# A change to a kernel

A Trainium2 kernel in Tile. Each change is traced through the code before it is run; then its result is given, and at the end why.

## The inputs

From the reference program:

~~~python
D_MODEL = 1024
BATCH = 1
SEQ = 2048
DEPTH = 1
CTX_LEN = 256
GRID_W = 64
M_HEADS = 4
M_DK = 128
M_DV = 128
M_QK = M_HEADS * M_DK
M_WIDTH = M_HEADS * M_DV
M_CHUNK = 128
CONV_K = 3
G_HEADS = 4
G_DK = 64
G_DV = 128
G_QK = G_HEADS * G_DK
G_WIDTH = G_HEADS * G_DV
G_RANK = 16
G_TAU = 16.0
G_CHUNK = 64
MIX_WIDTH = M_WIDTH + G_WIDTH
IN_COLS = 2 * M_QK + 2 * M_WIDTH + 4 * M_HEADS + 2 * G_QK + 2 * G_WIDTH + 2 * G_RANK
D_FF = ((8 * D_MODEL // 3 + 255) // 256) * 256
EPS = 1e-6
NEG = -1e30
kernel_name = "hymba_mlstm_gla_prefix_block"
_drawn_inputs = setup_inputs
def setup_inputs(seed: int = 0) -> dict:
    key = jax.random.key(seed)
    ks = jax.random.split(key, 24)
    f32 = jnp.float32
    D = D_MODEL
    def nrm(k, shape, s):
        return s * jax.random.normal(k, shape, f32)
    fb = jnp.linspace(3.0, 6.0, M_HEADS, dtype=f32)
    zb = jnp.zeros((M_HEADS,), f32)
    m_gate_base = jnp.concatenate([zb, fb, zb, fb])
    return {
        "x": nrm(ks[0], (BATCH, SEQ, D), 1.0),
        "c": nrm(ks[1], (BATCH, D), 1.0),
        "ctx": nrm(ks[2], (BATCH, CTX_LEN, D), 1.0),
        "c_ctx": nrm(ks[3], (D,), 1.0),
        "w_ada": nrm(ks[4], (DEPTH, D, 6 * D), 0.5 * D ** -0.5),
        "b_ada": nrm(ks[5], (DEPTH, 6 * D), 0.01),
        "g_mix": 1.0 + nrm(ks[6], (DEPTH, D), 0.02),
        "w_in": nrm(ks[7], (DEPTH, D, IN_COLS), D ** -0.5),
        "conv_w": nrm(ks[8], (DEPTH, CONV_K, CONV_K, 2 * M_QK), 1.0 / CONV_K),
        "m_gate_b": m_gate_base + nrm(ks[9], (DEPTH, 4 * M_HEADS), 0.1),
        "m_norm_g": 1.0 + nrm(ks[10], (DEPTH, M_WIDTH), 0.02),
        "g_gate_w": nrm(ks[11], (DEPTH, 2, G_RANK, G_QK), G_RANK ** -0.5),
        "g_gate_b": nrm(ks[12], (DEPTH, 2, G_QK), 0.01),
        "g_norm_g": 1.0 + nrm(ks[13], (DEPTH, G_WIDTH), 0.02),
        "w_out": nrm(ks[14], (DEPTH, MIX_WIDTH, D), MIX_WIDTH ** -0.5),
        "g_ffn": 1.0 + nrm(ks[15], (DEPTH, D), 0.02),
        "w_gu": nrm(ks[16], (DEPTH, D, 2 * D_FF), D ** -0.5),
        "w_down": nrm(ks[17], (DEPTH, D_FF, D), D_FF ** -0.5),
        "g_final": 1.0 + nrm(ks[18], (D,), 0.02),
    }
def setup_inputs(seed=0):
    import zlib
    import numpy as np
    out = dict(_drawn_inputs(seed))
    spreads = {}
    factors = {'ctx': 4.968,
     'c_ctx': 5.06,
     'b_ada': 4.703,
     'g_mix': 8.0,
     'm_norm_g': 64.0,
     'g_gate_w': 2.753,
     'g_gate_b': 64.0,
     'g_norm_g': 8.0,
     'g_ffn': 8.0,
     'g_final': 8.153,
     'conv_w': 5.372}
    for name, (base, spread) in spreads.items():
        noise = np.random.default_rng([zlib.crc32(name.encode()), seed]).standard_normal(out[name].shape)
        drawn = base * np.exp(spread * noise) if base else spread * noise
        out[name] = __import__('jax').numpy.asarray(drawn.astype(out[name].dtype))
    for name, factor in factors.items():
        out[name] = (out[name] * factor).astype(out[name].dtype)
    return out
~~~

## The kernel

This version passes the check below. Parts that the changes do not touch are left out, as marked.

~~~python
import math
from contextlib import ExitStack
import numpy as np
import concourse.bass as bass
import concourse.tile as tile
from concourse import mybir
from concourse._compat import with_exitstack
F32 = mybir.dt.float32
F32R = mybir.dt.float32r
U8 = mybir.dt.uint8
AF = mybir.ActivationFunctionType
ALU = mybir.AluOpType
P = 128
D = 1024
KT = 8
T = 2048
TCX = 256
NB = 4
BT = 512
NH = 4
DFF = 2816
FT = 22
FPARTS = [2, 4, 4, 4, 4, 4]
NEG = -1e30
EPS = 1e-6
DKS = 128.0 ** -0.5
LEVELS = [64, 32, 16, 8, 4, 2, 1]
RATE1 = 2
RATE2 = 1
C_BADA, C_GMIX, C_GFFN, C_GFIN, C_MN, C_GN, C_CONV, C_GGB, C_MGB, C_C, NPC = (
    0, 48, 56, 64, 72, 76, 80, 152, 156, 157, 173)
def unit_cols():
    r = np.arange
    u = {}
    for h in range(NH):
        u["q", h] = r(h * 128, h * 128 + 128)
        u["k", h] = r(512 + h * 128, 512 + h * 128 + 128)
        u["v", h] = r(1024 + h * 128, 1024 + h * 128 + 128)
        u["o", h] = r(1536 + h * 128, 1536 + h * 128 + 128)
        u["kq", h] = np.concatenate([r(2320 + h * 64, 2320 + h * 64 + 64), r(2064 + h * 64, 2064 + h * 64 + 64)])
        u["gv", h] = r(2576 + h * 128, 2576 + h * 128 + 128)
        u["gr", h] = r(3088 + h * 128, 3088 + h * 128 + 128)
    return u
UNIT_KEYS = [(n, h) for n in ("q", "k", "v", "o", "kq", "gv", "gr") for h in range(NH)]
UIDX = {k: i for i, k in enumerate(UNIT_KEYS)}
GATE_COLS = np.concatenate([np.arange(3600, 3632), np.arange(2048, 2052), np.arange(2056, 2060),
                            np.arange(2052, 2056), np.arange(2060, 2064)])
def pack(i):
    def units(w, cols):
        return np.ascontiguousarray(w[:, cols].reshape(KT, P, len(cols)).transpose(1, 0, 2))
    w_in = i["w_in"][0]
    uc = unit_cols()
    o = {}
    o["xT"] = i["x"][0].reshape(NB, BT, KT, P).transpose(0, 2, 3, 1)
    o["ctxT"] = i["ctx"][0].reshape(TCX, KT, P).transpose(1, 2, 0)
    o["win"] = np.stack([units(w_in, uc[k]) for k in UNIT_KEYS])
    o["wgate"] = units(w_in, GATE_COLS)
    o["wada0"] = i["w_ada"][0][:, :2 * D].reshape(KT, P, 2 * D)
    o["wada"] = np.stack([units(i["w_ada"][0], np.arange(u * P, u * P + P)) for u in range(16, 48)])
# ... lines 60 to 63 left out
    for n in FPARTS:
        blk = i["w_down"][0][f0 * P:(f0 + n) * P].reshape(n, P, KT, P)
        blk = blk.transpose(1, 2, 0, 3).reshape(P, n, KT, P).transpose(1, 0, 2, 3)
        wd.append(blk)
        f0 += n
    o["wdown"] = np.concatenate(wd)
    pc = np.zeros((P, NPC), np.float32)
    def col(c0, v):
        pc[:, c0:c0 + v.size // P] = v.reshape(-1, P).T
    col(C_BADA, i["b_ada"][0])
    col(C_GMIX, i["g_mix"][0])
# ... lines 75 to 78 left out
    cw = i["conv_w"][0].reshape(9, KT, P)
    pc[:, C_CONV:C_CONV + 72] = cw.transpose(2, 1, 0).reshape(P, 72)
    gb = i["g_gate_b"][0].reshape(2, NH, 64)
    pc[:64, C_GGB:C_GGB + 4] = gb[0].T
    pc[64:, C_GGB:C_GGB + 4] = gb[1].T
    mb = i["m_gate_b"][0]
    pc[32:48, C_MGB] = np.concatenate([mb[0:4], mb[8:12], mb[4:8], mb[12:16]])
    pc[:, C_C:C_C + 16] = np.stack([i["c"][0], i["c_ctx"]]).reshape(2, KT, P).transpose(2, 1, 0).reshape(P, 16)
    o["pc"] = pc
    gw = i["g_gate_w"][0]
    w2 = np.zeros((32, NH, P), np.float32)
    w2[:16, :, :64] = gw[0].reshape(16, NH, 64)
    w2[16:, :, 64:] = gw[1].reshape(16, NH, 64)
    o["w2"] = w2
    s = np.arange(P)
    o["ident"] = np.eye(P, dtype=np.float32)
    mneg = np.zeros((P, 2, P), np.float32)
    mneg[:, 0][s[:, None] > s[None]] = NEG
    mneg[:, 1][s[:, None] < s[None]] = NEG
    o["mneg"] = mneg
    lm = np.zeros((P, len(LEVELS), P), np.float32)
    for li, h in enumerate(LEVELS):
        lm[:, li] = (s[:, None] // h) == (s[None] // h)
    o["lmask"] = lm.reshape(P, len(LEVELS) * P)
    rm = np.ones((P, BT), np.float32)
    rm[:, ::P] = 0
    o["rmask"] = rm
    return {k: np.ascontiguousarray(v) for k, v in o.items()}
IN_SHAPES = dict(
    xT=(NB, KT, P, BT), ctxT=(KT, P, TCX), win=(28, P, KT, P), wgate=(P, KT, 48), wada0=(KT, P, 2 * D), wada=(32, P, KT, P),
    wout=(KT, P, KT, P), wgu=(2 * FT, P, KT, P), wdown=(FT, P, KT, P), pc=(P, NPC), w2=(32, NH, P),
    ident=(P, P), mneg=(P, 2, P), lmask=(P, len(LEVELS) * 128), rmask=(P, BT))
@with_exitstack
def block_kernel(ctx: ExitStack, tc: tile.TileContext, I, out, dbg=None, upto=99):
    nc = tc.nc
    V, G, S, PE = nc.vector, nc.gpsimd, nc.scalar, nc.tensor
    def dma(o, i):
        return nc.sync.dma_start(o, i)
    const = ctx.enter_context(tc.tile_pool(name="const", bufs=1))
    act = ctx.enter_context(tc.tile_pool(name="act", bufs=4))
    wp = ctx.enter_context(tc.tile_pool(name="wp", bufs=2))
    sp = ctx.enter_context(tc.tile_pool(name="sp", bufs=2))
    gen = ctx.enter_context(tc.tile_pool(name="gen", bufs=1))
    sm = ctx.enter_context(tc.tile_pool(name="sm", bufs=6))
    dr = ctx.enter_context(tc.tile_pool(name="dr", bufs=1, space=bass.MemoryType.DRAM))
    pmm = ctx.enter_context(tc.tile_pool(name="pmm", bufs=3, space=bass.MemoryType.PSUM))
    pps = ctx.enter_context(tc.tile_pool(name="pps", bufs=5, space=bass.MemoryType.PSUM))
    early_ctx = ExitStack()
    early = early_ctx.enter_context(tc.tile_pool(name="early", bufs=1))
    def ctile(shape, name, dt=F32, pool=const):
        return pool.tile(shape, dt, name=name)
    def alloc(tag, bufs):
        def f(shape=(P, BT), dt=F32):
            return gen.tile(list(shape), dt, name=tag, tag=tag, bufs=bufs)
        return f
    A_, B_, U_, M_ = alloc("ga", 5), alloc("gb", 5), alloc("gu", 4), alloc("gm", 4)
    def MM():
        return pmm.tile([P, BT], F32, name="mm")
    def PS(shape=(P, BT)):
        return pps.tile(list(shape), F32, name="ps")
    def small(n):
        return sm.tile([P, n], F32, name=f"sm{n}", tag=f"sm{n}")
    def dram(shape, name):
        return dr.tile(list(shape), F32, name=name)
    def loaded(name, shape, dt=F32, pool=const):
        t = ctile(shape, name, dt, pool)
        dma(t, I[name])
        return t
    def tb(b):
        return slice(b * BT, (b + 1) * BT)
    def cs(c):
        return slice(c * P, (c + 1) * P)
    pc = loaded("pc", [P, NPC])
    ident = loaded("ident", [P, P])
    cy = ctile([P, 16], "cy", pool=early)
    ct = ctile([P, 16], "ct", pool=early)
    V.tensor_scalar(cy, pc[:, C_C:C_C + 16], 0.5, None, ALU.mult)
    S.activation(ct, cy, AF.Tanh)
    csl = ctile([P, KT, 32], "csl", pool=early)
    G.memset(csl, 0.0)
    V.scalar_tensor_tensor(csl[:, :, 0:2], ct.rearrange("p (k c) -> p k c", c=2), 1.0,
                           cy.rearrange("p (k c) -> p k c", c=2), ALU.add, ALU.mult)
    cx1 = ctile([P, KT], "cx1")
    V.tensor_copy(cx1, csl[:, :, 0])
    ada = [act.tile([P, 4, 2 * D], F32, name="ada", tag="A") for _ in range(2)]
    for k in range(KT):
        dma(ada[k // 4][:, k % 4], I["wada0"][k])
    mrow = [PS() for _ in range(4)]
    for k in range(KT):
        for q in range(4):
            PE.matmul(mrow[q][0:32], csl[:, k], ada[k // 4][:, k % 4, q * BT:(q + 1) * BT], start=(k == 0), stop=(k == KT - 1))
    mrs = [M_() for _ in range(4)]
    for q in range(4):
        S.copy(mrs[q][0:32], mrow[q][0:32])
    modc = ctile([P, 48, 2], "modc")
    mps = PS()
    for u in range(16):
        PE.matmul(mps[:, 2 * u:2 * u + 2], mrs[u // 4][0:32, cs(u % 4)], ident[0:32, 0:2], start=True, stop=True)
    V.tensor_tensor(modc[:, 0:16], mps[:, 0:32].rearrange("p (u c) -> p u c", c=2),
                    pc[:, C_BADA:C_BADA + 16, None].broadcast_to([P, 16, 2]), ALU.add)
    a1 = ctile([P, 2, KT], "a1")
    b1 = ctile([P, 2, KT], "b1")
    for c in range(2):
        V.scalar_tensor_tensor(a1[:, c], modc[:, 8:16, c], 1.0, pc[:, C_GMIX:C_GMIX + 8], ALU.add, ALU.mult)
        V.tensor_copy(b1[:, c], modc[:, 0:8, c])
    ones = ctile([P, P], "ones")
# ... lines 185 to 187 left out
    convw = ctile([P, 72], "convw")
    V.tensor_scalar(convw, pc[:, C_CONV:C_CONV + 72], 0.5, None, ALU.mult)
    sgn = ctile([P, 1], "sgn")
    G.memset(sgn[0:64], 1.0 / 16)
# ... lines 192 to 195 left out
    ncol = ctile([P, 8], "ncol")
    V.tensor_scalar(ncol, pc[:, C_MN:C_MN + 8], 0.5, None, ALU.mult)
    d_kT = dram([NH, P, T], "d_kT")
    d_qT = dram([NH, P, T], "d_qT")
    d_v = dram([NH, NB, P, 4 * 129], "d_v")
    d_kq = dram([NH, P, T], "d_kq")
    d_gv = dram([NH, NB, P, BT], "d_gv")
    d_bt = dram([NH, P, T], "d_bt")
    d_btc = dram([NH, P, TCX], "d_btc")
    d_o = dram([8, P, T], "d_o")
    d_hn = dram([8, P, T], "d_hn")
    d_cf = dram([NH, P, 16, 129], "d_cf")
    d_cb = dram([NH, P, 16, 129], "d_cb")
    d_s = dram([NH, P, 16, P], "d_s")
    d_cf0 = dram([NH, P, 129], "d_cf0")
    d_s0 = dram([NH, P, P], "d_s0")
    d_zg = dram([16, T], "d_zg")
    d_zgc = dram([16, TCX], "d_zgc")
    d_nm = dram([P, P], "d_nm")
    d_bg = dram([2, P], "d_bg")
    d_mp = dram([2, P], "d_mp")
    def load_w(src, n=P):
        st = sp.tile([P, KT, n], F32, name="st", tag="st")
        dma(st, src)
        w = wp.tile([P, 2, KT, n], F32R, name="w", tag="w")
        S.copy(w[:, 0], st)
        G.tensor_tensor(w[:, 1], st, w[:, 0].bitcast(F32), ALU.subtract)
        return w
    def proj(w, h, n, m=P):
        ps = MM()
        o = ps[0:m, 0:n]
        for k in range(KT):
            PE.matmul(o, w[:, 0, k], h[:, k, 0], start=(k == 0), stop=False)
            PE.matmul(o, w[:, 0, k], h[:, k, 1], start=False, stop=False)
            PE.matmul(o, w[:, 1, k], h[:, k, 0], start=False, stop=(k == KT - 1))
        return o
    def rms_bc(sq_of, n, al):
        acc = al()
        for k in range(KT):
            if k == 0:
                S.activation(acc[:, :n], sq_of(0), AF.Square)
            else:
                t = al()
                S.activation(t[:, :n], sq_of(k), AF.Square)
                V.tensor_tensor(acc[:, :n], acc[:, :n], t[:, :n], ALU.add)
        nj = n // P
        ps = PS()
        for j in range(nj):
            PE.matmul(ps[:, 2 * j:2 * j + 2], acc[:, cs(j)], ones[:, 0:2], start=True, stop=True)
        r = small(4)
        V.tensor_scalar(r[:, :nj], ps[:, 0:2 * nj:2], 1.0 / D, EPS, ALU.mult, ALU.add)
        G.tensor_tensor(r[:, :nj], r[:, :nj], mhalf[:, :nj], ALU.pow)
        dg = al()
        for j in range(nj):
            V.tensor_scalar(dg[:, cs(j)], ident, r[:, j:j + 1], None, ALU.mult)
        bc = PS()
        PE.matmul(bc[:, :n], ones, dg[:, :n], start=True, stop=True)
        return bc
    def norm_mod(xs, n, Ac, Bc, h, al):
        bc = rms_bc(lambda k: xs[k][:, :n], n, al)
        for k in range(KT):
            t = al()
            V.scalar_tensor_tensor(t[:, :n], xs[k][:, :n], Ac[:, k:k + 1], bc[:, :n], ALU.mult, ALU.mult)
            S.activation(h[:, k, 0], t[:, :n], AF.Identity, bias=Bc[:, k:k + 1])
            V.scalar_tensor_tensor(h[:, k, 1], t[:, :n], Bc[:, k:k + 1], h[:, k, 0].bitcast(F32), ALU.add, ALU.subtract)
    hc = act.tile([P, KT, 2, TCX], F32R, name="hc", tag="A")
    cxv = []
    for k in range(4):
        v = U_().rearrange("p (a n) -> p a n", a=2)
        dma(v, I["ctxT"][2 * k:2 * k + 2].rearrange("k p n -> p k n"))
        cxv += [v[:, 0], v[:, 1]]
    norm_mod(cxv, TCX, a1[:, 1], b1[:, 1], hc, B_)
    mneg = loaded("mneg", [P, 2, P])
    lmask = ctile([P, len(LEVELS) * P], "lmask", U8)
    lst = sp.tile([P, KT, P], F32, name="st", tag="st").rearrange("p a b -> p (a b)")[:, :len(LEVELS) * P]
    dma(lst, I["lmask"])
    G.tensor_copy(lmask, lst)
    rmask = loaded("rmask", [P, BT], pool=early)
    w2 = loaded("w2", [32, NH, P], pool=early)
    zr = [ctile([P, 2, 4, 64], f"zr{i}") for i in range(2)]
    for t in zr:
        G.memset(t[0:64, 0], 0.0)
        G.memset(t[64:128, 1], 0.0)
    hT = []
    def make_h(b):
        h = act.tile([P, KT, 2, BT], F32R, name="hT", tag="A")
        xs = []
        for k in range(KT):
            t = A_() if k % 2 else U_()
            dma(t, I["xT"][b, k])
            xs.append(t)
        norm_mod(xs, BT, a1[:, 0], b1[:, 0], h, B_)
        hT.append(h)
    def bt_scan(glr, n, h, al):
        ps = PS()
        PE.matmul(ps[:, :n], w2[:, h], glr, start=True, stop=True)
        t = al()
        bias = pc[:, C_GGB + h:C_GGB + h + 1]
        S.activation(t[:, :n], ps[:, :n], AF.Abs, bias=bias)
        S.activation(t[:, :n], t[:, :n], AF.Exp, scale=-1.0)
        S.activation(t[:, :n], t[:, :n], AF.Ln, bias=1.0)
        m = al()
        V.tensor_scalar(m[:, :n], ps[:, :n], bias, 0.0, ALU.add, ALU.min)
        G.tensor_tensor(m[0:64, :n], m[0:64, :n], t[0:64, :n], ALU.subtract)
        G.tensor_tensor(m[64:128, :n], t[64:128, :n], m[64:128, :n], ALU.subtract)
        bt = al()
        V.tensor_tensor_scan(bt[0:64, :n], rmask[0:64, :n], m[0:64, :n], 0.0, ALU.mult, ALU.add)
        V.tensor_tensor_scan(bt[64:128, :n][:, ::-1], rmask[64:128, :n], m[64:128, :n][:, ::-1], 0.0, ALU.mult, ALU.add)
        return bt
    def to_tok(src, n):
        ps = PS()
        for j in range(n // P):
            PE.transpose(ps[:, cs(j)], src[:, cs(j)], ident)
        return ps
    def silu2(y, t, out_):
        S.activation(t, y, AF.Tanh)
        V.scalar_tensor_tensor(out_, t, 1.0, y, ALU.add, ALU.mult)
    def v_aug(src, n, t):
        ps = to_tok(src, n)
        nch = n // P
        tv = t[:, 0:nch * 129].rearrange("p (c e) -> p c e", e=129)
        S.copy(tv[:, :, 0:P], ps[:, :n].rearrange("p (c e) -> p c e", e=P))
        G.memset(tv[:, :, P:P + 1], 1.0)
        return tv
    def gla_kpp(kk, bt, n):
        nch = n // P
        e = B_()
        ev = e[:, :n].rearrange("p (c t) -> p c t", t=P)
        bv = bt[:, :n].rearrange("p (c t) -> p c t", t=P)
        G.tensor_tensor(ev[0:64], bv[0:64, :, P - 1:P].broadcast_to([64, nch, P]), bv[0:64], ALU.subtract)
        G.tensor_tensor(ev[64:128], bv[64:128], bv[64:128, :, 0:1].broadcast_to([64, nch, P]), ALU.subtract)
        S.activation(e[:, :n], e[:, :n], AF.Exp, scale=1.0 / 16)
        G.tensor_tensor(e[:, :n], e[:, :n], kk[:, :n], ALU.mult)
        dec = small(4)
        S.activation(dec[0:64, :nch], bv[0:64, :, P - 1], AF.Exp, scale=1.0 / 16)
        S.activation(dec[64:128, :nch], bv[64:128, :, 0], AF.Exp, scale=-1.0 / 16)
        ps = to_tok(e, n)
        kt = B_()
        S.copy(kt[:, :n], ps[:, :n])
        return kt, dec
    def logsig(f, n):
        t = B_()
        S.activation(t[:, :n], f[:, :n], AF.Abs)
        S.activation(t[:, :n], t[:, :n], AF.Exp, scale=-1.0)
        S.activation(t[:, :n], t[:, :n], AF.Ln, bias=1.0)
        V.scalar_tensor_tensor(t[:, :n], f[:, :n], 0.0, t[:, :n], ALU.min, ALU.subtract)
        return t
    def scan2(o, i, n, op, init):
        on = ones[:, 0:1].broadcast_to([P, n])
        V.tensor_tensor_scan(o[0:64, :n], on[0:64], i[0:64, :n], init, ALU.mult, op)
        V.tensor_tensor_scan(o[64:128, :n][:, ::-1], on[64:128], i[64:128, :n][:, ::-1], init, ALU.mult, op)
    queue = []
    def run_bg(n):
        while n > 0 and queue:
            try:
                next(queue[0])
                n -= 1
            except StopIteration:
                queue.pop(0)
    def gate_rows(z, n, zrow):
        zs = M_()
        S.copy(zs[0:32, :n], z[0:32])
        S.activation(zs[32:48, :n], z[32:48], AF.Identity, bias=pc[32:48, C_MGB:C_MGB + 1])
        dma(zrow, zs[32:48, :n])
        return zs
    wg = load_w(I["wgate"], 48)
    zs = gate_rows(proj(wg, hc, TCX, 48), TCX, d_zgc)
    for h in range(NH):
        bt = bt_scan(zs[0:32, :TCX], TCX, h, B_)
        dma(d_btc[h], bt[:, :TCX])
    mctx = ctile([P, 1], "mctx")
    wsc = ctile([P, 2, 2, 4], "wsc", pool=early)
    def ctx_gates():
        ic = A_()
        fc = A_()
        G.memset(ic[:, :TCX], 0.0)
        G.memset(fc[:, :TCX], 0.0)
        dma(ic[0:4, :TCX], d_zgc[0:4])
        dma(ic[64:68, :TCX], d_zgc[4:8])
        dma(fc[0:4, :TCX], d_zgc[8:12])
        dma(fc[64:68, :TCX], d_zgc[12:16])
        lf = logsig(fc, TCX)
        bc_ = B_()
        scan2(bc_, lf, TCX, ALU.add, 0.0)
        gcx = B_()
        V.tensor_tensor(gcx[:, :TCX], ic[:, :TCX], bc_[:, :TCX], ALU.subtract)
        gmx = ctile([P, 1], "gmx", pool=early)
        V.tensor_reduce(gmx, gcx[:, :TCX], mybir.AxisListType.X, ALU.max)
        V.tensor_tensor(mctx[0:64], gmx[0:64], bc_[0:64, TCX - 1:TCX], ALU.add)
        V.tensor_tensor(mctx[64:128], gmx[64:128], bc_[64:128, 0:1], ALU.add)
        V.tensor_scalar(gcx[:, :TCX], gcx[:, :TCX], gmx, None, ALU.subtract)
        S.activation(gcx[:, :TCX], gcx[:, :TCX], AF.Exp)
        ps = to_tok(gcx, TCX)
        V.tensor_scalar(wsc, ps[:, :TCX].rearrange("p (a d r) -> p a d r", a=2, d=2)[:, :, :, 0:4], DKS, None, ALU.mult)
    ctx_gates()
    make_h(0)
    def conv_ctx(ps, ci):
        y = M_()
        u = M_()
        S.copy(u[:, :TCX], ps)
        cwc = lambda t: convw[:, ci * 9 + t:ci * 9 + t + 1]
        V.tensor_scalar(y[:, :TCX], u[:, :TCX], cwc(4), None, ALU.mult)
        V.scalar_tensor_tensor(y[:, 1:TCX], u[:, 0:TCX - 1], cwc(3), y[:, 1:TCX], ALU.mult, ALU.add)
        V.scalar_tensor_tensor(y[:, 0:TCX - 1], u[:, 1:TCX], cwc(5), y[:, 0:TCX - 1], ALU.mult, ALU.add)
        silu2(y[:, :TCX], u[:, :TCX], u[:, :TCX])
        return u
    for h in range(NH):
        z = proj(load_w(I["win"][UIDX["gv", h]]), hc, TCX)
        t = M_()
        S.copy(t[:, :TCX], z)
        ps = to_tok(t, TCX)
        gv = A_()
        S.copy(gv[:, :TCX], ps[:, :TCX])
        z = proj(load_w(I["win"][UIDX["kq", h]]), hc, TCX)
        kk = A_()
        S.copy(kk[0:64, :TCX], z[0:64])
        S.copy(kk[64:128, :TCX], z[0:64])
        bt = A_()
        dma(bt[:, :TCX], d_btc[h])
        kt, dec = gla_kpp(kk, bt, TCX)
        ps = PS()
        for a in range(2):
            PE.matmul(ps[:, cs(a)], kt[:, cs(a)], gv[:, cs(a)], start=True, stop=True)
        s0 = B_()
        S.copy(s0[:, 0:256], ps[:, 0:256])
        V.scalar_tensor_tensor(s0[0:64, 256:384], s0[0:64, 0:128], dec[0:64, 1:2], s0[0:64, 128:256], ALU.mult, ALU.add)
        V.scalar_tensor_tensor(s0[64:128, 256:384], s0[64:128, 128:256], dec[64:128, 0:1], s0[64:128, 0:128], ALU.mult, ALU.add)
        dma(d_s0[h], s0[:, 256:384])
        dma(d_s[h, 64:128, 15], s0[64:128, 256:384])
    make_h(1)
    for h in range(NH):
        z = proj(load_w(I["win"][UIDX["v", h]]), hc, TCX)
        t = M_()
        S.copy(t[:, :TCX], z)
        va = v_aug(t, TCX, A_([P, 4 * 129]))
        z = proj(load_w(I["win"][UIDX["k", h]]), hc, TCX)
        kc = conv_ctx(z, 4 + h)
        ps = to_tok(kc, TCX)
        kt = B_()
        S.copy(kt[:, :TCX], ps[:, :TCX])
        ci = U_([P, 2, 129])
        for d in range(2):
            wv = B_([P, 2, 129])
            for a in range(2):
                V.tensor_scalar(wv[:, a], va[:, a], wsc[:, a, d, h:h + 1], None, ALU.mult)
            ps = PS()
            for a in range(2):
                PE.matmul(ps[:, 0:129], kt[:, cs(a)], wv[:, a], start=(a == 0), stop=(a == 1))
            S.copy(ci[:, d], ps[:, 0:129])
        dma(d_cf0[h], ci[:, 0])
        dma(d_cb[h, :, 15], ci[:, 1])
    for b in range(2, NB):
        make_h(b)
    wg = load_w(I["wgate"], 48)
    for b in range(NB):
        zs = gate_rows(proj(wg, hT[b], BT, 48), BT, d_zg[:, tb(b)])
        for h in range(NH):
            bt = bt_scan(zs[0:32], BT, h, B_)
            dma(d_bt[h, :, tb(b)], bt)
    gT = ctile([P, P], "gT")
    wsT = ctile([P, P], "wsT")
    flT = ctile([P, P], "flT")
    mpb = ctile([P, P], "mpb")
    mlb = ctile([P, P], "mlb", pool=early)
    wcb = ctile([P, P], "wcb")
    def m_tables():
        ir = A_()
        fr = A_()
        dma(ir[:, :P], d_zg[0:8].rearrange("r (c t) -> (r c) t", t=P))
        dma(fr[:, :P], d_zg[8:16].rearrange("r (c t) -> (r c) t", t=P))
        lf = logsig(fr, P)
        br = B_()
        scan2(br, lf, P, ALU.add, 0.0)
        gr = B_()
        V.tensor_tensor(gr[:, :P], ir[:, :P], br[:, :P], ALU.subtract)
        cm = B_()
        scan2(cm, gr, P, ALU.max, NEG)
        bg = small(4)
        for (d, e) in ((0, P - 1), (1, 0)):
            s_ = slice(64 * d, 64 * d + 64)
            V.tensor_copy(bg[s_, 0:1], br[s_, e:e + 1])
            V.tensor_copy(bg[s_, 1:2], cm[s_, e:e + 1])
        dma(d_bg.rearrange("j r -> r j"), bg[:, 0:2])
        BR = ctile([68, 2, 16], "BR", pool=early)
        dma(BR[0:4], d_bg[:, 0:64].rearrange("j (h c) -> h j c", c=16))
        dma(BR[64:68], d_bg[:, 64:128].rearrange("j (h c) -> h j c", c=16))
        mst = ctile([68, 17], "mst", pool=early)
        mm = ctile([68, 2, 16], "mm2", pool=early)
        V.tensor_copy(mst[0:4, 0:1], mctx[0:4])
        V.tensor_copy(mst[64:68, 16:17], mctx[64:68])
        V.tensor_tensor_scan(mst[0:4, 1:17], BR[0:4, 1], BR[0:4, 0], mctx[0:4], ALU.max, ALU.add)
        V.tensor_tensor_scan(mst[64:68, 0:16][:, ::-1], BR[64:68, 1][:, ::-1], BR[64:68, 0][:, ::-1], mctx[64:68],
                             ALU.max, ALU.add)
        for s_, o in ((slice(0, 4), 0), (slice(64, 68), 1)):
            V.tensor_copy(mm[s_, 0], mst[s_, o:o + 16])
            V.tensor_tensor(mm[s_, 1], mst[s_, o:o + 16], BR[s_, 1], ALU.max)
            dma(d_mp[:, 64 * o:64 * o + 64].rearrange("j (h c) -> h j c", c=16), mm[s_])
        mpc = small(4)
        dma(mpc[:, 0:2], d_mp.rearrange("j r -> r j"))
        dma(mpb, d_mp[0:1].broadcast_to([P, P]))
        dma(mlb, d_mp[1:2].broadcast_to([P, P]))
        Mr = B_()
        V.tensor_scalar(Mr[:, :P], cm[:, :P], mpc[:, 0:1], None, ALU.max)
        V.tensor_scalar(Mr[:, P:2 * P], Mr[:, :P], -1.0, None, ALU.mult)
        dma(d_nm, Mr[:, P:2 * P])
        V.tensor_tensor(Mr[:, 2 * P:3 * P], Mr[:, :P], br[:, :P], ALU.add)
        ps = PS()
        PE.transpose(ps[:, 0:P], gr[:, :P], ident)
        PE.transpose(ps[:, P:2 * P], Mr[:, 2 * P:3 * P], ident)
        V.tensor_copy(gT, ps[:, 0:P])
        S.activation(flT, ps[:, P:2 * P], AF.Exp, scale=-1.0)
        V.tensor_tensor(wsT, gT, mlb, ALU.subtract)
        S.activation(wsT, wsT, AF.Exp)
        V.tensor_scalar(wsT, wsT, DKS, None, ALU.mult)
        V.tensor_tensor(wcb, mpb, mlb, ALU.subtract)
        S.activation(wcb, wcb, AF.Exp)
    m_tables()
    early_ctx.close()
    pads = ctx.enter_context(tc.tile_pool(name="pads", bufs=1))
    def tok_unit(kind, h):
        w = load_w(I["win"][UIDX[kind, h]])
        for b in range(NB):
            z = proj(w, hT[b], BT)
            t = M_()
            S.copy(t, z)
            o = M_([P, 4 * 129])
            if kind == "v":
                v_aug(t, BT, o)
                dma(d_v[h, b], o)
            else:
                ps = to_tok(t, BT)
                S.copy(o[:, :BT], ps)
                dma(d_gv[h, b], o[:, :BT])
            yield
    def conv_unit(kind, h):
        w = load_w(I["win"][UIDX[kind, h]])
        ci = h if kind == "q" else 4 + h
        dst = d_qT if kind == "q" else d_kT
        pt, ys = {}, {}
        def pad(b):
            if b not in pt:
                pt[b] = pads.tile([P, 10, 64], F32, name="pad", tag="pad", bufs=3)
            return pt[b]
        def conv(b):
            y, p = ys[b], pt[b]
            yv = y.rearrange("p (r c) -> p r c", c=64)
            for dy in range(3):
                for dx in range(3):
                    if dy == 1 and dx == 1:
                        continue
                    r0 = 1 if (b == 0 and dy == 0) else 0
                    r1 = 7 if (b == NB - 1 and dy == 2) else 8
                    c0, c1 = max(0, 1 - dx), min(64, 65 - dx)
                    o = yv[:, r0:r1, c0:c1]
                    cc = ci * 9 + dy * 3 + dx
                    V.scalar_tensor_tensor(o, p[:, r0 + dy:r1 + dy, c0 + dx - 1:c1 + dx - 1], convw[:, cc:cc + 1], o,
                                           ALU.mult, ALU.add)
            t = M_()
            silu2(y, t, t)
            dma(dst[h, :, tb(b)], t)
        for b in range(NB):
            z = proj(w, hT[b], BT)
            zv = z.rearrange("p (r c) -> p r c", c=64)
            p = pad(b)
            S.copy(p[:, 1:9], zv)
            y = M_()
            S.activation(y, z, AF.Copy, scale=convw[:, ci * 9 + 4:ci * 9 + 5])
            ys[b] = y
            if b + 1 < NB:
                G.tensor_copy(pad(b + 1)[:, 0], p[:, 8])
            if b > 0:
                G.tensor_copy(pad(b - 1)[:, 9], p[:, 1])
                conv(b - 1)
            if b == NB - 1:
                conv(b)
            yield
    def kq_unit(h):
        w = load_w(I["win"][UIDX["kq", h]])
        for b in range(NB):
            z = proj(w, hT[b], BT)
            kq = M_()
            S.activation(kq, z, AF.Copy, scale=kqs)
            dma(d_kq[h, :, tb(b)], kq)
            yield
    def gate_unit(kind, h):
        w = load_w(I["win"][UIDX[kind, h]])
        i = h if kind == "o" else 4 + h
        for b in range(NB):
            z = proj(w, hT[b], BT)
            t = M_()
            S.activation(t, z, AF.Tanh, scale=0.5)
            if kind == "gr":
                V.scalar_tensor_tensor(t, t, 1.0, z, ALU.add, ALU.mult)
            dma(d_o[i, :, tb(b)], t)
            yield
    def state_m(h):
        st = {}
        def cf_tile(b):
            if b not in st:
                st[b] = A_([P, 4, 129])
            return st[b]
        dma(cf_tile(0)[:, 0], d_cf0[h])
        xb = {}
        for b in range(NB):
            kT = A_()
            dma(kT, d_kT[h, :, tb(b)])
            va = A_([P, 4, 129])
            dma(va.rearrange("p c e -> p (c e)"), d_v[h, b])
            ps = to_tok(kT, BT)
            kt = B_()
            S.copy(kt, ps)
            cf = cf_tile(b)
            xb[b] = U_([P, 4, 129])
            wvs = []
            for d in range(2):
                r0 = d * 64 + h * 16 + 4 * b
                wv = B_([P, 4, 129])
                G.tensor_tensor(wv, va, wsT[:, r0:r0 + 4, None].broadcast_to([P, 4, 129]), ALU.mult)
                wvs.append(wv)
            yield
            for c in range(4):
# ... lines 617 to 642 left out
        def sf_tile(b):
            if b not in sf:
                sf[b] = B_([P, 4, P])
            return sf[b]
# ... lines 647 to 670 left out
        pt = A_()
# ... lines 672 to 691 left out
        ps = to_tok(hs, BT)
        S.activation(junk, ps, AF.Copy, scale=ncol[:, i:i + 1])
        dma(d_hn[i, :, tb(b)], junk)
        yield
    def scan_m(h, b):
        kT, qT, va = A_(), A_(), A_([P, 4, 129])
# ... lines 698 to 704 left out
        for d in range(2):
# ... lines 706 to 708 left out
            C = U_([P, 4, 129])
# ... lines 710 to 740 left out
        KK, QQ, bt, gv, st = A_(), A_(), A_(), A_(), U_()
# ... lines 742 to 773 left out
        ps = PS()
# ... lines 775 to 779 left out
        S.activation(e, bt, AF.Exp, scale=sgn)
# ... lines 781 to 789 left out
    def ada_rest(u):
        st = sp.tile([P, KT, P], F32, name="st", tag="st")
        dma(st, I["wada"][u - 16])
        G.tensor_tensor(st, st, cx1[:, :, None].broadcast_to([P, KT, P]), ALU.mult)
        G.tensor_tensor(st[:, 0:4], st[:, 0:4], st[:, 4:8], ALU.add)
        G.tensor_tensor(st[:, 0:2], st[:, 0:2], st[:, 2:4], ALU.add)
        G.tensor_tensor(st[:, 0], st[:, 0], st[:, 1], ALU.add)
        ps = PS()
        PE.matmul(ps[:, 0:2], st[:, 0], ones[:, 0:2], start=True, stop=True)
        V.tensor_scalar(modc[:, u], ps[:, 0:2], pc[:, C_BADA + u:C_BADA + u + 1], None, ALU.add)
    PAIRS = [(0, 1), (2, 3)]
    ada_todo = list(range(16, 48))
    nstep = [0]
    def drive(gens, rate):
        for g in gens:
            for _ in g:
                nstep[0] += 1
                if nstep[0] % 3 == 0 and ada_todo:
                    ada_rest(ada_todo.pop(0))
                run_bg(rate)
# ... lines 810 to 812 left out
        queue.extend(scan_g(h, b) for b in PAIRS[0])
# ... lines 814 to 817 left out
        queue.extend(scan_m(h, b) for b in PAIRS[0])
# ... lines 819 to 827 left out
    def mix_prep(b):
        m = act.tile([P, KT, 2, BT], F32R, name="mix", tag="A")
# ... lines 830 to 841 left out
    def sweep2(pr, rate):
        mixes = [mix_prep(b) for b in pr]
        x1 = act.tile([P, 2, KT, BT], F32, name="x1", tag="A")
        h2 = []
        for j, b in enumerate(pr):
# ... lines 847 to 853 left out
            h = act.tile([P, KT, 2, BT], F32R, name="h2", tag="A")
            norm_mod([x1[:, j, k] for k in range(KT)], BT, a2, b2, h, M_)
            h2.append(h)
        ff = act.tile([P, 4, 2, 2, BT], F32R, name="ff", tag="A")
# ... lines 858 to 893 left out
    def final(x1, pr):
        for j, b in enumerate(pr):
            bc = rms_bc(lambda k: x1[:, j, k], BT, M_)
            for k in range(KT):
                t = M_()
                V.scalar_tensor_tensor(t, x1[:, j, k], pc[:, C_GFIN + k:C_GFIN + k + 1], bc, ALU.mult, ALU.mult)
                dma(out[b, k], t)
    queue.extend(f(h, b) for b in PAIRS[1] for h in range(NH) for f in (scan_g, scan_m))
# ... lines 902 to 910 left out
def kernel(**inputs):
# ... lines 912 to 915 left out
    I = {k: nc.dram_tensor(f"in_{k}_dram", v.shape, mybir.dt.from_np(v.dtype), kind="ExternalInput").ap()
         for k, v in arrays.items()}
    out = nc.dram_tensor("out_0_dram", (NB, KT, P, BT), F32, kind="ExternalOutput").ap()
# ... lines 919 to 924 left out
~~~

## The check

Each version is built for the chip and then run in the instruction-level simulator with its race detector on. The run must end, and the outputs must be finite and agree with the reference within bounds. A version can fail by a data race, a semaphore race, a deadlock, NaN or inf, wrong values, a read of memory that it has not written, or a refusal by the build. The simulator fills memory that was never written with NaN and refuses most reads of bytes that still belong to an earlier tile. Tile gives a tile its slot at its first write; tiles of one tag take their slots in the order in which the code first writes them, while other ready work may be reordered; a deadlock over slots is found when the kernel is built.

## Change 1, to the kernel above

~~~diff
--- before.py
+++ after.py
@@ -123,8 +123,7 @@
     dr = ctx.enter_context(tc.tile_pool(name="dr", bufs=1, space=bass.MemoryType.DRAM))
     pmm = ctx.enter_context(tc.tile_pool(name="pmm", bufs=3, space=bass.MemoryType.PSUM))
     pps = ctx.enter_context(tc.tile_pool(name="pps", bufs=5, space=bass.MemoryType.PSUM))
-    early_ctx = ExitStack()
-    early = early_ctx.enter_context(tc.tile_pool(name="early", bufs=1))
+    pads = ctx.enter_context(tc.tile_pool(name="pads", bufs=1))
     def ctile(shape, name, dt=F32, pool=const):
         return pool.tile(shape, dt, name=name)
     def alloc(tag, bufs):
@@ -150,11 +149,11 @@
         return slice(c * P, (c + 1) * P)
     pc = loaded("pc", [P, NPC])
     ident = loaded("ident", [P, P])
-    cy = ctile([P, 16], "cy", pool=early)
-    ct = ctile([P, 16], "ct", pool=early)
+    cy = ctile([P, 16], "cy")
+    ct = ctile([P, 16], "ct")
     V.tensor_scalar(cy, pc[:, C_C:C_C + 16], 0.5, None, ALU.mult)
     S.activation(ct, cy, AF.Tanh)
-    csl = ctile([P, KT, 32], "csl", pool=early)
+    csl = U_()[:, 0:KT * 32].rearrange("p (k c) -> p k c", c=32)
     G.memset(csl, 0.0)
     V.scalar_tensor_tensor(csl[:, :, 0:2], ct.rearrange("p (k c) -> p k c", c=2), 1.0,
                            cy.rearrange("p (k c) -> p k c", c=2), ALU.add, ALU.mult)
@@ -210,6 +209,12 @@
     d_cf0 = dram([NH, P, 129], "d_cf0")
     d_s0 = dram([NH, P, P], "d_s0")
     d_zg = dram([16, T], "d_zg")
+    d_glr = dram([32, T], "d_glr")
+    d_glrc = dram([32, TCX], "d_glrc")
+    d_kqc = dram([NH, 64, TCX], "d_kqc")
+    d_gvc = dram([NH, P, TCX], "d_gvc")
+    d_kc = dram([NH, P, TCX], "d_kc")
+    d_vc = dram([NH, P, 2 * 129], "d_vc")
     d_zgc = dram([16, TCX], "d_zgc")
     d_nm = dram([P, P], "d_nm")
     d_bg = dram([2, P], "d_bg")
@@ -270,8 +275,11 @@
     lst = sp.tile([P, KT, P], F32, name="st", tag="st").rearrange("p a b -> p (a b)")[:, :len(LEVELS) * P]
     dma(lst, I["lmask"])
     G.tensor_copy(lmask, lst)
-    rmask = loaded("rmask", [P, BT], pool=early)
-    w2 = loaded("w2", [32, NH, P], pool=early)
+    rmask = U_()
+    dma(rmask, I["rmask"])
+    w2t = U_()
+    w2 = w2t[0:32].rearrange("p (h m) -> p h m", h=NH)
+    dma(w2, I["w2"])
     zr = [ctile([P, 2, 4, 64], f"zr{i}") for i in range(2)]
     for t in zr:
         G.memset(t[0:64, 0], 0.0)
@@ -281,27 +289,34 @@
         h = act.tile([P, KT, 2, BT], F32R, name="hT", tag="A")
         xs = []
         for k in range(KT):
-            t = A_() if k % 2 else U_()
+            t = A_()
             dma(t, I["xT"][b, k])
             xs.append(t)
         norm_mod(xs, BT, a1[:, 0], b1[:, 0], h, B_)
         hT.append(h)
-    def bt_scan(glr, n, h, al):
-        ps = PS()
-        PE.matmul(ps[:, :n], w2[:, h], glr, start=True, stop=True)
-        t = al()
-        bias = pc[:, C_GGB + h:C_GGB + h + 1]
-        S.activation(t[:, :n], ps[:, :n], AF.Abs, bias=bias)
-        S.activation(t[:, :n], t[:, :n], AF.Exp, scale=-1.0)
-        S.activation(t[:, :n], t[:, :n], AF.Ln, bias=1.0)
-        m = al()
-        V.tensor_scalar(m[:, :n], ps[:, :n], bias, 0.0, ALU.add, ALU.min)
-        G.tensor_tensor(m[0:64, :n], m[0:64, :n], t[0:64, :n], ALU.subtract)
-        G.tensor_tensor(m[64:128, :n], t[64:128, :n], m[64:128, :n], ALU.subtract)
-        bt = al()
-        V.tensor_tensor_scan(bt[0:64, :n], rmask[0:64, :n], m[0:64, :n], 0.0, ALU.mult, ALU.add)
-        V.tensor_tensor_scan(bt[64:128, :n][:, ::-1], rmask[64:128, :n], m[64:128, :n][:, ::-1], 0.0, ALU.mult, ALU.add)
-        return bt
+    def bt_scan(glr, n, dst):
+        ms, ts = [], []
+        for h in range(NH):
+            ps = PS()
+            PE.matmul(ps[:, :n], w2[:, h], glr, start=True, stop=True)
+            t, m = B_(), B_() if h == 0 else A_()
+            bias = pc[:, C_GGB + h:C_GGB + h + 1]
+            S.activation(t[:, :n], ps[:, :n], AF.Abs, bias=bias)
+            S.activation(t[:, :n], t[:, :n], AF.Exp, scale=-1.0)
+            V.tensor_scalar(m[:, :n], ps[:, :n], bias, 0.0, ALU.add, ALU.min)
+            ms.append(m)
+            ts.append(t)
+        yield
+        for h in range(NH):
+            t, m = ts[h], ms[h]
+            S.activation(t[:, :n], t[:, :n], AF.Ln, bias=1.0)
+            G.tensor_tensor(t[0:64, :n], m[0:64, :n], t[0:64, :n], ALU.subtract)
+            G.tensor_tensor(t[64:128, :n], t[64:128, :n], m[64:128, :n], ALU.subtract)
+            V.tensor_tensor_scan(m[0:64, :n], rmask[0:64, :n], t[0:64, :n], 0.0, ALU.mult, ALU.add)
+            V.tensor_tensor_scan(m[64:128, :n][:, ::-1], rmask[64:128, :n], t[64:128, :n][:, ::-1], 0.0, ALU.mult, ALU.add)
+            dma(dst(h), m[:, :n])
+            if h % 2:
+                yield
     def to_tok(src, n):
         ps = PS()
         for j in range(n // P):
@@ -352,19 +367,18 @@
                 n -= 1
             except StopIteration:
                 queue.pop(0)
-    def gate_rows(z, n, zrow):
+    def gate_rows(z, n, zrow, lrow):
         zs = M_()
         S.copy(zs[0:32, :n], z[0:32])
         S.activation(zs[32:48, :n], z[32:48], AF.Identity, bias=pc[32:48, C_MGB:C_MGB + 1])
         dma(zrow, zs[32:48, :n])
-        return zs
-    wg = load_w(I["wgate"], 48)
-    zs = gate_rows(proj(wg, hc, TCX, 48), TCX, d_zgc)
-    for h in range(NH):
-        bt = bt_scan(zs[0:32, :TCX], TCX, h, B_)
-        dma(d_btc[h], bt[:, :TCX])
+        dma(lrow, zs[0:32, :n])
+    def bt_task(src, n, dst):
+        g = A_()
+        dma(g[0:32, :n], src)
+        yield from bt_scan(g[0:32, :n], n, dst)
     mctx = ctile([P, 1], "mctx")
-    wsc = ctile([P, 2, 2, 4], "wsc", pool=early)
+    wsc = ctile([P, 2, 2, 4], "wsc")
     def ctx_gates():
         ic = A_()
         fc = A_()
@@ -379,16 +393,53 @@
         scan2(bc_, lf, TCX, ALU.add, 0.0)
         gcx = B_()
         V.tensor_tensor(gcx[:, :TCX], ic[:, :TCX], bc_[:, :TCX], ALU.subtract)
-        gmx = ctile([P, 1], "gmx", pool=early)
+        gmx = ctile([P, 1], "gmx")
         V.tensor_reduce(gmx, gcx[:, :TCX], mybir.AxisListType.X, ALU.max)
         V.tensor_tensor(mctx[0:64], gmx[0:64], bc_[0:64, TCX - 1:TCX], ALU.add)
         V.tensor_tensor(mctx[64:128], gmx[64:128], bc_[64:128, 0:1], ALU.add)
         V.tensor_scalar(gcx[:, :TCX], gcx[:, :TCX], gmx, None, ALU.subtract)
         S.activation(gcx[:, :TCX], gcx[:, :TCX], AF.Exp)
+        yield
         ps = to_tok(gcx, TCX)
         V.tensor_scalar(wsc, ps[:, :TCX].rearrange("p (a d r) -> p a d r", a=2, d=2)[:, :, :, 0:4], DKS, None, ALU.mult)
-    ctx_gates()
-    make_h(0)
+        yield
+    def ctx_state_g(h):
+        kk, bt, gv = A_(), A_(), A_()
+        for i in range(2):
+            dma(kk[64 * i:64 * i + 64, :TCX], d_kqc[h])
+        dma(bt[:, :TCX], d_btc[h])
+        dma(gv[:, :TCX], d_gvc[h])
+        kt, dec = gla_kpp(kk, bt, TCX)
+        yield
+        ps = PS()
+        for a in range(2):
+            PE.matmul(ps[:, cs(a)], kt[:, cs(a)], gv[:, cs(a)], start=True, stop=True)
+        s0 = B_()
+        S.copy(s0[:, 0:256], ps[:, 0:256])
+        V.scalar_tensor_tensor(s0[0:64, 256:384], s0[0:64, 0:128], dec[0:64, 1:2], s0[0:64, 128:256], ALU.mult, ALU.add)
+        V.scalar_tensor_tensor(s0[64:128, 256:384], s0[64:128, 128:256], dec[64:128, 0:1], s0[64:128, 0:128], ALU.mult, ALU.add)
+        dma(d_s0[h], s0[:, 256:384])
+        dma(d_s[h, 64:128, 15], s0[64:128, 256:384])
+        yield
+    def ctx_state_m(h):
+        kc, vt = A_(), A_([P, 2, 129])
+        dma(kc[:, :TCX], d_kc[h])
+        dma(vt.rearrange("p a e -> p (a e)"), d_vc[h])
+        ps = to_tok(kc, TCX)
+        kt = B_()
+        S.copy(kt[:, :TCX], ps[:, :TCX])
+        ci = B_([P, 2, 129])
+        for d in range(2):
+            wv = B_([P, 2, 129])
+            for a in range(2):
+                V.tensor_scalar(wv[:, a], vt[:, a], wsc[:, a, d, h:h + 1], None, ALU.mult)
+            ps = PS()
+            for a in range(2):
+                PE.matmul(ps[:, 0:129], kt[:, cs(a)], wv[:, a], start=(a == 0), stop=(a == 1))
+            S.copy(ci[:, d], ps[:, 0:129])
+        dma(d_cf0[h], ci[:, 0])
+        dma(d_cb[h, :, 15], ci[:, 1])
+        yield
     def conv_ctx(ps, ci):
         y = M_()
         u = M_()
@@ -399,64 +450,41 @@
         V.scalar_tensor_tensor(y[:, 0:TCX - 1], u[:, 1:TCX], cwc(5), y[:, 0:TCX - 1], ALU.mult, ALU.add)
         silu2(y[:, :TCX], u[:, :TCX], u[:, :TCX])
         return u
+    gate_rows(proj(load_w(I["wgate"], 48), hc, TCX, 48), TCX, d_zgc, d_glrc)
+    make_h(0)
     for h in range(NH):
         z = proj(load_w(I["win"][UIDX["gv", h]]), hc, TCX)
         t = M_()
         S.copy(t[:, :TCX], z)
         ps = to_tok(t, TCX)
-        gv = A_()
-        S.copy(gv[:, :TCX], ps[:, :TCX])
+        V.tensor_copy(t[:, :TCX], ps[:, :TCX])
+        dma(d_gvc[h], t[:, :TCX])
         z = proj(load_w(I["win"][UIDX["kq", h]]), hc, TCX)
-        kk = A_()
-        S.copy(kk[0:64, :TCX], z[0:64])
-        S.copy(kk[64:128, :TCX], z[0:64])
-        bt = A_()
-        dma(bt[:, :TCX], d_btc[h])
-        kt, dec = gla_kpp(kk, bt, TCX)
-        ps = PS()
-        for a in range(2):
-            PE.matmul(ps[:, cs(a)], kt[:, cs(a)], gv[:, cs(a)], start=True, stop=True)
-        s0 = B_()
-        S.copy(s0[:, 0:256], ps[:, 0:256])
-        V.scalar_tensor_tensor(s0[0:64, 256:384], s0[0:64, 0:128], dec[0:64, 1:2], s0[0:64, 128:256], ALU.mult, ALU.add)
-        V.scalar_tensor_tensor(s0[64:128, 256:384], s0[64:128, 128:256], dec[64:128, 0:1], s0[64:128, 0:128], ALU.mult, ALU.add)
-        dma(d_s0[h], s0[:, 256:384])
-        dma(d_s[h, 64:128, 15], s0[64:128, 256:384])
-    make_h(1)
+        t = M_()
+        S.copy(t[0:64, :TCX], z[0:64])
+        dma(d_kqc[h], t[0:64, :TCX])
+        if h == 2:
+            make_h(1)
     for h in range(NH):
         z = proj(load_w(I["win"][UIDX["v", h]]), hc, TCX)
         t = M_()
         S.copy(t[:, :TCX], z)
-        va = v_aug(t, TCX, A_([P, 4 * 129]))
+        o = M_([P, 2 * 129])
+        v_aug(t, TCX, o)
+        dma(d_vc[h], o)
         z = proj(load_w(I["win"][UIDX["k", h]]), hc, TCX)
         kc = conv_ctx(z, 4 + h)
-        ps = to_tok(kc, TCX)
-        kt = B_()
-        S.copy(kt[:, :TCX], ps[:, :TCX])
-        ci = U_([P, 2, 129])
-        for d in range(2):
-            wv = B_([P, 2, 129])
-            for a in range(2):
-                V.tensor_scalar(wv[:, a], va[:, a], wsc[:, a, d, h:h + 1], None, ALU.mult)
-            ps = PS()
-            for a in range(2):
-                PE.matmul(ps[:, 0:129], kt[:, cs(a)], wv[:, a], start=(a == 0), stop=(a == 1))
-            S.copy(ci[:, d], ps[:, 0:129])
-        dma(d_cf0[h], ci[:, 0])
-        dma(d_cb[h, :, 15], ci[:, 1])
-    for b in range(2, NB):
-        make_h(b)
+        dma(d_kc[h], kc[:, :TCX])
+        if h == 1:
+            make_h(2)
+    make_h(3)
     wg = load_w(I["wgate"], 48)
     for b in range(NB):
-        zs = gate_rows(proj(wg, hT[b], BT, 48), BT, d_zg[:, tb(b)])
-        for h in range(NH):
-            bt = bt_scan(zs[0:32], BT, h, B_)
-            dma(d_bt[h, :, tb(b)], bt)
+        gate_rows(proj(wg, hT[b], BT, 48), BT, d_zg[:, tb(b)], d_glr[:, tb(b)])
     gT = ctile([P, P], "gT")
     wsT = ctile([P, P], "wsT")
     flT = ctile([P, P], "flT")
     mpb = ctile([P, P], "mpb")
-    mlb = ctile([P, P], "mlb", pool=early)
     wcb = ctile([P, P], "wcb")
     def m_tables():
         ir = A_()
@@ -476,11 +504,13 @@
             V.tensor_copy(bg[s_, 0:1], br[s_, e:e + 1])
             V.tensor_copy(bg[s_, 1:2], cm[s_, e:e + 1])
         dma(d_bg.rearrange("j r -> r j"), bg[:, 0:2])
-        BR = ctile([68, 2, 16], "BR", pool=early)
+        mt = B_()
+        mlb = mt[:, 0:P]
+        BR = mt[0:68, P:P + 32].rearrange("p (j c) -> p j c", c=16)
+        mst = mt[0:68, P + 32:P + 49]
+        mm = mt[0:68, P + 64:P + 96].rearrange("p (j c) -> p j c", c=16)
         dma(BR[0:4], d_bg[:, 0:64].rearrange("j (h c) -> h j c", c=16))
         dma(BR[64:68], d_bg[:, 64:128].rearrange("j (h c) -> h j c", c=16))
-        mst = ctile([68, 17], "mst", pool=early)
-        mm = ctile([68, 2, 16], "mm2", pool=early)
         V.tensor_copy(mst[0:4, 0:1], mctx[0:4])
         V.tensor_copy(mst[64:68, 16:17], mctx[64:68])
         V.tensor_tensor_scan(mst[0:4, 1:17], BR[0:4, 1], BR[0:4, 0], mctx[0:4], ALU.max, ALU.add)
@@ -509,9 +539,14 @@
         V.tensor_scalar(wsT, wsT, DKS, None, ALU.mult)
         V.tensor_tensor(wcb, mpb, mlb, ALU.subtract)
         S.activation(wcb, wcb, AF.Exp)
-    m_tables()
-    early_ctx.close()
-    pads = ctx.enter_context(tc.tile_pool(name="pads", bufs=1))
+        yield
+    queue.append(bt_task(d_glrc, TCX, lambda h: d_btc[h]))
+    queue.append(ctx_gates())
+    for b in range(NB):
+        queue.append(bt_task(d_glr[:, tb(b)], BT, lambda h, b=b: d_bt[h, :, tb(b)]))
+    queue.extend(ctx_state_g(h) for h in range(NH))
+    queue.append(m_tables())
+    queue.extend(ctx_state_m(h) for h in range(NH))
     def tok_unit(kind, h):
         w = load_w(I["win"][UIDX[kind, h]])
         for b in range(NB):
~~~

### Trace

1. Hunks in the diff's order.
   - Pools: `early` goes, and `pads` opens at the start, beside all the others. The line `A_, B_, U_, M_ = alloc("ga", 5), alloc("gb", 5), alloc("gu", 4), alloc("gm", 4)` lies between hunks and stays.
   - `cy` and `ct` move to `const`; `csl` becomes a view of a `gu` tile.
   - Six new DRAM tiles: `d_glr`, `d_glrc`, `d_kqc`, `d_gvc`, `d_kc`, `d_vc`.
   - `rmask` and `w2t` become `gu` tiles.
   - `make_h`: `t = A_()` for all eight k.
   - `bt_scan` becomes a generator using `gb` and `ga`.
   - `gate_rows` also stores rows 0 to 31; `bt_task` is new.
   - `ctx_gates` becomes a generator; `wsc` and `gmx` move to `const`. `ctx_state_g` and `ctx_state_m` are new.
   - The main context loops store to DRAM; `make_h` calls are moved.
   - `m_tables`: `mlb`, `BR`, `mst` and `mm` are views of one `gb` tile. It becomes a generator, and the tasks are queued.

2. Space, since `pads` now coexists with everything.
   - `act`: 4 × 32768 = 131072. `wp`: 2 × 8192 = 16384. `sp`: 2 × 4096 = 8192.
   - `gen`: 18 slots of at most 2064 bytes, padded to 2080, gives 37440. `pads`: 3 × 2560 = 7680. `sm4`: 6 × 32 = 192.
   - `const` printed: pc 704, ident 512, cx1 32, modc 384, a1 and b1 128, ones 512, convw 288, sgn 32, ncol 32, mneg 1024, lmask 896, zr 4096, mctx 32, and five tables 2560. That is 11232.
   - New in `const`: cy 64, ct 64, wsc 64, gmx 32, so 224.
   - Total: 131072 + 16384 + 8192 + 37440 + 7680 + 192 + 11232 + 224 = 212416. The Trainium skill's SBUF page gives about 208 KiB usable. That leaves about 400 bytes for the tiles in lines left out (`mhalf`, `kqs`, `a2`, `b2` and any others). The earlier version already held `pads` with `const` once `early` closed, so the peak grows by the 224 only. The printed lines show no overflow, but the margin is thin and the total cannot be completed.

3. `csl` in a `gu` slot. KT·32 = 256 columns of 512 are used. The G memset writes all 256 before V writes the first two of each group and before the matmuls read them. Its last reader is the ada matmul at k = 7 or the `cx1` copy. The four `U_()` tiles of `cxv` follow: three take free slots and the fourth waits for `csl`. None of `csl`'s readers needs `cxv`. This order is sound.

4. `rmask` and `w2t`. Their first writes need `gu` slots from `cxv` tiles, whose last readers are in `norm_mod(cxv, ...)`, already emitted. They then hold two of four slots until the last `bt_task`. `make_h` no longer takes `gu`, which is evidently the reason for its change. The bt tasks stand at the queue's head, ahead of anything printed that asks for `U_`. How the left-out lines order `state_m` and the scans is not visible.

5. `make_h(0)`: do eight live x tiles fit in `ga`?
   - Trips k = 0 to 4: each `A_()` is first written by `dma(t, I["xT"][b, k])` and takes one of five slots. No `ga` tile was in use before this: `ctx_gates` is only queued, `hc` uses `gu` and `gb`, and `gate_rows` uses `gm`. So all five slots are free, which is the best case.
   - Trip k = 5: the sixth write needs the slot of x0, once x0 is released.
   - x0's readers are `S.activation(acc[:, :n], sq_of(0), AF.Square)` in `rms_bc`, and afterwards `V.scalar_tensor_tensor(t[:, :n], xs[k][:, :n], Ac[:, k:k + 1], bc[:, :n], ...)` in `norm_mod`. The release waits for both.
   - The second reader needs `bc`, which is `PE.matmul(bc[:, :n], ones, dg[:, :n], ...)`. `dg` needs `r`, `r` needs the matmuls over `acc`, and `acc` needs the Squares of k = 1 to 7.
   - The Square of k = 5 reads x5, which cannot be loaded before x0 is released.

6. Is there an escape from that cycle? x1 to x4 have the same second reader, so no other of the five slots frees earlier. `norm_mod` is called once, after the loop, with the full list `xs`, so no norm read precedes the last load. Reordering ready work does not help, because the chain is made of true data dependences. `bufs` for `ga` is passed per tile as 5, and the hunk headers show lines 131 to 149 untouched. The old line `t = A_() if k % 2 else U_()` held four in `ga` and four in `gu`, and both fit. The new one needs eight in five. The cycle is x5 write → x0 release → `bc` → Square(5) → x5 write. It closes on every schedule and for each of the four calls.

7. `bt_scan` slots. `bt_task` holds g in `ga`. h = 0 takes two `gb`; h = 1 to 3 take one `gb` and one `ga` each. That makes five `gb` and four `ga` with g, within five each. In `t, m = B_(), B_() if h == 0 else A_()` the conditional binds to the second element only, as counted here. Forward half m − log, reversed half log − m: the signs match the old code, with the scan now reading t and writing m.

8. Context data through DRAM. `d_kqc[h]` is written from `t[0:64]` and read into both halves. `d_gvc[h]` is overwritten in `t` after the transpose has read it, ordered by the dependence through `ps`. `v_aug(t, TCX, o)` fills 2 × 129 columns, matching `d_vc`. `d_btc` is written by the first queued task, before `ctx_state_g`. Each has a writer before its read.

9. `m_tables`: `gb` use is t, br, gr, cm, mt, then Mr. That is six requests, but `lf` dies at the scan that makes br, so Mr takes its slot. BR, mst and mm occupy columns 128–159, 160–176 and 192–223, and mlb 0–127; all are disjoint. `BR[64:68]` and `mst[64:68]` keep the base of partition 64. `ctx_state_m` uses kt, ci and two wv in `gb`, four of five.

10. Weighing. The tasks, DRAM routes and views read as consistent. The thin space margin is only possible trouble, with 224 bytes of growth. The `ga` shortage is certain from the printed lines: eight tiles simultaneously live against five slots, first met in `make_h(0)`, long before any queued work. The forecast is a slot deadlock, reported when the kernel is built.

Verdict before the run: it deadlocks (chance of passing: 3 in 100).

### Result

The version deadlocked.

~~~text
DeadlockException: Deadlock detected!
Tile ga_354 (needed by I-355, InstDMACopy from kernel.py::116) is waiting for a slot of tag 'ga' (without tag= or offset=, a tile's tag is its name) of pool 'gen' (bufs=5); all of that tag's slots are held by ga_344, ga_346, ga_348, ga_350, ga_352.
Tile gm_794 (needed by I-795, InstTensorCopy from kernel.py::464) is waiting for a slot of tag 'gm' (without tag= or offset=, a tile's tag is its name) of pool 'gen' (bufs=4); all of that tag's slots are held by gm_460, gm_530, gm_600, gm_757.
Tile mm_880 (needed by I-881, InstMatmult from kernel.py::233) is waiting for a slot of tag 'mm' (without tag= or offset=, a tile's tag is its name) of pool 'pmm' (bufs=3); all of that tag's slots are held by mm_769, mm_802, mm_841.
Tile w_1042 (needed by I-1043, InstTensorCopy from kernel.py::226) is waiting for a slot of tag 'w' (without tag= or offset=, a tile's tag is its name) of pool 'wp' (bufs=2); all of that tag's slots are held by w_877, w_916.
Tile st_1118 (needed by I-1119, InstDMACopy from kernel.py::116) is waiting for a slot of tag 'st' (without tag= or offset=, a tile's tag is its name) of pool 'sp' (bufs=2); all of that tag's slots are held by st_1040, st_1079.
If the tiles on a line above must be live at the same time, raise bufs= for their tag or give some of them another tag.
  line 954, in kernel: with tile.TileContext(nc) as tc:
~~~

## Trying a fix

Steps 5 and 6 of the trace found this. Tile ga_354, loaded by I-355, is x5 in `make_h(0)`; ga_344, ga_346, ga_348, ga_350 and ga_352 are x0 to x4. The gm, mm, w and st lines, ga_354 aside, likely are work stalled behind it.

~~~diff
--- before.py
+++ after.py
@@ -290,5 +290,5 @@
         xs = []
         for k in range(KT):
-            t = A_()
+            t = A_() if k < 5 else B_()
             dma(t, I["xT"][b, k])
             xs.append(t)
~~~

Five x tiles fill `ga` and three take `gb`, leaving two `gb` slots for `acc` and the rotating `t`; `dg` follows the last `t`. No queued task runs during `make_h`, and `gu` stays free of it, so `rmask` and `w2t` cannot block a load. Space is unchanged. The remaining risk is a second fault behind this one: the thin margin in SBUF, or the queued tasks against the line that reads `d_cf0` or left-out lines that want `gu`. Chance of passing: 86 in 100.

The patched version passed the check.

The pass confirms five slots of `ga` plus three of `gb` for the eight x tiles; the patched version was not run on a chip. The patch cures the fault. The three x tiles in `gb` leave two of its five slots to `acc` and the temporaries until the first of those x tiles is released, and the last three loads of a block need slots that earlier `gb` tiles have released. The forecast's risks, the margin in SBUF, the line that reads `d_cf0` and the left-out users of `gu`, did not come true.

## Why change 1 failed

The rule comes from the code and the message: a tag must have as many slots as it has tiles live at once, and a tile that is read again after a reduction over the whole list stays live past the end of that reduction, until its later read is done. The passing kernel's `t = A_() if k % 2 else U_()` kept four tiles in `ga` (5 slots) and four in `gu` (4 slots), so all eight could be loaded.

On a chip. The build stops while the instructions are being ordered, so no program exists and nothing reaches a chip.

The trace in hindsight. The forecast before the run was right, and for the real cause: steps 5 and 6 decide the case, and both hold. The space margin that step 2 left open is settled, since the patched version keeps the same pools and builds. It also keeps the `gu` residence of `rmask` and `w2t`, whose effect in step 4 rested on left-out lines, and the routes of steps 7 to 9, and passes with them.

To carry over. When a change gives a tag more tiles, as by moving the tiles of a loop from two tags to one, count how many tiles of that tag must be live at once and compare that with the tag's `bufs`. A tile that is read again after a reduction over the whole list counts through that reduction. Here each tile is read again after the reduction, so all eight need slots together.
